# Slot-table store and its per-quad reloads moved from the SP and Pool queues to the Activation queue

A Trainium2 kernel in raw Bass, reviewed for correctness before it was run.

## The reference

~~~python
import jax, jax.numpy as jnp
from jax import lax
import numpy as np
D_MODEL = 1024
BATCH = 1
SEQ = 512
DEPTH = 1
DEC_BATCH = 8
DEC_SEQ = 1
PAST_LEN = 2048
PAGE_SIZE = 128
MIX_WIDTH = D_MODEL
N_ATT_HEADS = 8
QK_NOPE = 64
QK_ROPE = 32
V_HEAD = 64
ATT_WIDTH = N_ATT_HEADS * V_HEAD
Q_LORA = 384
KV_LORA = 256
ROPE_THETA = 10000.0
SM_SCALE = (QK_NOPE + QK_ROPE) ** -0.5
REC_WIDTH = MIX_WIDTH - ATT_WIDTH
REC_BLOCKS = 8
REC_BLOCK_W = REC_WIDTH // REC_BLOCKS
CONV_W = 4
LRU_C = 8.0
N_GROUPS = 4
EXPERTS_PER_GROUP = 8
N_EXPERTS = N_GROUPS * EXPERTS_PER_GROUP
TOP_K = 2
D_EXPERT = 256
Q_BLOCK = 128
ALPHA = (2.0 * DEPTH) ** 0.25
BETA = (8.0 * DEPTH) ** -0.25
LN_EPS = 1e-5
RMS_EPS = 1e-6
NEG_INF = -1e30
IN_WIDTH = Q_LORA + KV_LORA + QK_ROPE + 2 * REC_WIDTH
_SPLITS = (Q_LORA, Q_LORA + KV_LORA, Q_LORA + KV_LORA + QK_ROPE, Q_LORA + KV_LORA + QK_ROPE + REC_WIDTH)
kernel_name = "hymba_mla_rglru_hmoe_deepnorm_step"
def _rmsnorm(x, g):
    xf = x.astype(jnp.float32)
    y = xf * lax.rsqrt(jnp.mean(xf * xf, axis=-1, keepdims=True) + RMS_EPS)
    return (y * g.astype(jnp.float32)).astype(x.dtype)
def _layernorm(x, g, b):
    xf = x.astype(jnp.float32)
    mu = jnp.mean(xf, axis=-1, keepdims=True)
    xc = xf - mu
    var = jnp.mean(xc * xc, axis=-1, keepdims=True)
    return (xc * lax.rsqrt(var + LN_EPS) * g.astype(jnp.float32) + b.astype(jnp.float32)).astype(x.dtype)
def _rope_tables(pos):
    half = QK_ROPE // 2
    inv = ROPE_THETA ** (-(jnp.arange(half, dtype=jnp.float32) * 2.0 / QK_ROPE))
    ang = pos.astype(jnp.float32)[:, None] * inv[None, :]
    return jnp.cos(ang), jnp.sin(ang)
def _rope(x, cos, sin):
    x1, x2 = jnp.split(x.astype(jnp.float32), 2, axis=-1)
    return jnp.concatenate([x1 * cos - x2 * sin, x2 * cos + x1 * sin], axis=-1).astype(x.dtype)
def _project(x, pos, w_in, q_norm_g, w_uq, kv_norm_g):
    z = jnp.einsum('btd,de->bte', x, w_in)
    q_lat, kv_lat, k_pe, rec_x, rec_gate = jnp.split(z, _SPLITS, axis=-1)
    q = jnp.einsum('btq,qhe->bthe', _rmsnorm(q_lat, q_norm_g), w_uq)
    q_nope, q_pe = q[..., :QK_NOPE], q[..., QK_NOPE:]
    cos, sin = _rope_tables(pos)
    q_pe = _rope(q_pe, cos[None, :, None, :], sin[None, :, None, :])
    k_pe = _rope(k_pe, cos[None], sin[None])
    c_kv = _rmsnorm(kv_lat, kv_norm_g)
    return q_nope, q_pe, c_kv, k_pe, rec_x, rec_gate
def _mla_prompt(q_nope, q_pe, c_kv, k_pe, w_uk, w_uv):
    B, S = c_kv.shape[0], c_kv.shape[1]
    k_nope = jnp.einsum('bsc,chn->bshn', c_kv, w_uk)
    v = jnp.einsum('bsc,chv->bshv', c_kv, w_uv)
    nb = S // Q_BLOCK
    qn = q_nope.reshape(B, nb, Q_BLOCK, N_ATT_HEADS, QK_NOPE).transpose(1, 0, 2, 3, 4)
    qp = q_pe.reshape(B, nb, Q_BLOCK, N_ATT_HEADS, QK_ROPE).transpose(1, 0, 2, 3, 4)
    kpos = jnp.arange(S)
    def block(args):
        qn_b, qp_b, i = args
        s = (jnp.einsum('bqhn,bkhn->bhqk', qn_b, k_nope)
             + jnp.einsum('bqhr,bkr->bhqk', qp_b, k_pe)).astype(jnp.float32) * SM_SCALE
        qpos = i * Q_BLOCK + jnp.arange(Q_BLOCK)
        s = jnp.where(kpos[None, :] <= qpos[:, None], s, NEG_INF)
        p = jax.nn.softmax(s, axis=-1).astype(v.dtype)
        return jnp.einsum('bhqk,bkhv->bqhv', p, v)
    o = lax.map(block, (qn, qp, jnp.arange(nb)))
    return o.transpose(1, 0, 2, 3, 4).reshape(B, S, N_ATT_HEADS * V_HEAD)
def _mla_sample(q_nope, q_pe, c_new, kpe_new, cache_kv_latent, cache_k_rope, page_table, w_uk, w_uv):
    Bd, T = c_new.shape[0], c_new.shape[1]
    c_past = cache_kv_latent[page_table].reshape(Bd, -1, KV_LORA)
    kpe_past = cache_k_rope[page_table].reshape(Bd, -1, QK_ROPE)
    P = c_past.shape[1]
    q_lat = jnp.einsum('bthn,chn->bthc', q_nope, w_uk)
    s_past = (jnp.einsum('bthc,bpc->bhtp', q_lat, c_past)
              + jnp.einsum('bthr,bpr->bhtp', q_pe, kpe_past)).astype(jnp.float32)
    s_new = (jnp.einsum('bthc,buc->bhtu', q_lat, c_new)
             + jnp.einsum('bthr,bur->bhtu', q_pe, kpe_new)).astype(jnp.float32)
    causal = jnp.arange(T)[None, :] <= jnp.arange(T)[:, None]
    s_new = jnp.where(causal, s_new, NEG_INF)
    p = jax.nn.softmax(jnp.concatenate([s_past, s_new], axis=-1) * SM_SCALE, axis=-1)
    p_past = p[..., :P].astype(c_past.dtype)
    p_new = p[..., P:].astype(c_new.dtype)
    o_lat = (jnp.einsum('bhtp,bpc->bthc', p_past, c_past)
             + jnp.einsum('bhtu,buc->bthc', p_new, c_new))
    o = jnp.einsum('bthc,chv->bthv', o_lat, w_uv)
    return o.reshape(Bd, T, N_ATT_HEADS * V_HEAD)
def _rglru_block(rec_x, rec_gate, conv_state, h0, conv_w, conv_b, w_rg, b_rg, w_ig, b_ig, lru_lambda):
    B, T = rec_x.shape[0], rec_x.shape[1]
    xp = jnp.concatenate([conv_state.astype(rec_x.dtype), rec_x], axis=1)
    xc = conv_b + sum(xp[:, k:k + T] * conv_w[k] for k in range(CONV_W))
    new_conv = xp[:, T:]
    xb = xc.reshape(B, T, REC_BLOCKS, REC_BLOCK_W)
    r = jax.nn.sigmoid((jnp.einsum('btnd,nde->btne', xb, w_rg).reshape(B, T, REC_WIDTH) + b_rg).astype(jnp.float32))
    i = jax.nn.sigmoid((jnp.einsum('btnd,nde->btne', xb, w_ig).reshape(B, T, REC_WIDTH) + b_ig).astype(jnp.float32))
    log_a = -LRU_C * jax.nn.softplus(-lru_lambda.astype(jnp.float32)) * r
    a = jnp.exp(log_a)
    u = jnp.sqrt(-jnp.expm1(2.0 * log_a)) * (i * xc.astype(jnp.float32))
    def step(h, au):
        a_t, u_t = au
        h = a_t * h + u_t
        return h, h
    h_last, hs = lax.scan(step, h0.astype(jnp.float32), (jnp.swapaxes(a, 0, 1), jnp.swapaxes(u, 0, 1)))
    y = jnp.swapaxes(hs, 0, 1) * jax.nn.gelu(rec_gate.astype(jnp.float32))
    return y.astype(rec_x.dtype), new_conv, h_last.astype(h0.dtype)
def _hier_moe(x, w_group, b_group, w_expert, b_expert, w_gate_up, w_down):
    B, T, D = x.shape
    xt = x.reshape(B * T, D)
    n = xt.shape[0]
    rows = jnp.arange(n)
    g_logits = jnp.einsum('nd,dg->ng', xt, w_group).astype(jnp.float32)
    g_prob = jax.nn.softmax(g_logits, axis=-1)
    g_sel = jnp.argmax(g_logits + b_group.astype(jnp.float32), axis=-1)
    e_logits = jnp.einsum('nd,de->ne', xt, w_expert).astype(jnp.float32).reshape(n, N_GROUPS, EXPERTS_PER_GROUP)
    e_sel = e_logits[rows, g_sel]
    e_bias = b_expert.astype(jnp.float32).reshape(N_GROUPS, EXPERTS_PER_GROUP)[g_sel]
    _, top_i = lax.top_k(e_sel + e_bias, TOP_K)
    top_p = jax.nn.softmax(jnp.take_along_axis(e_sel, top_i, axis=-1), axis=-1)
    gates_k = g_prob[rows, g_sel][:, None] * top_p
    expert_idx = g_sel[:, None] * EXPERTS_PER_GROUP + top_i
    gate = jnp.sum(jax.nn.one_hot(expert_idx, N_EXPERTS, dtype=jnp.float32) * gates_k[..., None], axis=1)
    y = jnp.zeros((n, D), jnp.float32)
    for e in range(N_EXPERTS):
        gu = xt @ w_gate_up[e]
        h = jax.nn.silu(gu[:, :D_EXPERT]) * gu[:, D_EXPERT:]
        y = y + gate[:, e:e + 1] * (h @ w_down[e]).astype(jnp.float32)
    return y.astype(x.dtype).reshape(B, T, D)
def _merge_and_ffn(x, att_o, rec_o, att_out_g, rec_out_g, w_out, ln1_g, ln1_b,
                   w_group, b_group, w_expert, b_expert, w_gate_up, w_down, ln2_g, ln2_b):
    mixed = jnp.concatenate([_rmsnorm(att_o, att_out_g), _rmsnorm(rec_o, rec_out_g)], axis=-1)
    mix = jnp.einsum('bte,ed->btd', mixed, w_out)
    x1 = _layernorm(ALPHA * x + mix, ln1_g, ln1_b)
    ffn = _hier_moe(x1, w_group, b_group, w_expert, b_expert, w_gate_up, w_down)
    return _layernorm(ALPHA * x1 + ffn, ln2_g, ln2_b)
def setup_inputs(seed: int = 0) -> dict:
    key = jax.random.key(seed)
    ks = jax.random.split(key, 40)
    f32 = jnp.float32
    n_pages = PAST_LEN // PAGE_SIZE
    n_used = DEC_BATCH * n_pages
    n_pool = (n_used * 5) // 4
    def nrm(k, shape, scale):
        return jax.random.normal(k, shape, f32) * scale
    u = jax.random.uniform(ks[19], (REC_WIDTH,), f32, 0.9, 0.999)
    a0 = u ** (1.0 / LRU_C)
    return {
        'x_prompt': nrm(ks[0], (BATCH, SEQ, D_MODEL), 1.0),
        'x_sample': nrm(ks[1], (DEC_BATCH, DEC_SEQ, D_MODEL), 1.0),
        'cache_kv_latent': nrm(ks[2], (n_pool, PAGE_SIZE, KV_LORA), 1.0),
        'cache_k_rope': nrm(ks[3], (n_pool, PAGE_SIZE, QK_ROPE), 1.0),
        'state_conv': nrm(ks[4], (DEC_BATCH, CONV_W - 1, REC_WIDTH), 1.0),
        'state_rec': nrm(ks[5], (DEC_BATCH, REC_WIDTH), 0.5),
        'page_table': jax.random.permutation(ks[6], n_pool)[:n_used].reshape(DEC_BATCH, n_pages).astype(jnp.int32),
        'w_in': nrm(ks[7], (D_MODEL, IN_WIDTH), D_MODEL ** -0.5),
        'q_norm_g': 1.0 + nrm(ks[8], (Q_LORA,), 0.01),
        'w_uq': nrm(ks[9], (Q_LORA, N_ATT_HEADS, QK_NOPE + QK_ROPE), Q_LORA ** -0.5),
        'kv_norm_g': 1.0 + nrm(ks[10], (KV_LORA,), 0.01),
        'w_uk': nrm(ks[11], (KV_LORA, N_ATT_HEADS, QK_NOPE), KV_LORA ** -0.5),
        'w_uv': nrm(ks[12], (KV_LORA, N_ATT_HEADS, V_HEAD), KV_LORA ** -0.5 * BETA),
        'conv_w': nrm(ks[13], (CONV_W, REC_WIDTH), CONV_W ** -0.5),
        'conv_b': nrm(ks[14], (REC_WIDTH,), 0.01),
        'w_rg': nrm(ks[15], (REC_BLOCKS, REC_BLOCK_W, REC_BLOCK_W), REC_BLOCK_W ** -0.5),
        'b_rg': nrm(ks[16], (REC_WIDTH,), 0.01),
        'w_ig': nrm(ks[17], (REC_BLOCKS, REC_BLOCK_W, REC_BLOCK_W), REC_BLOCK_W ** -0.5),
        'b_ig': nrm(ks[18], (REC_WIDTH,), 0.01),
        'lru_lambda': jnp.log(a0) - jnp.log1p(-a0),
        'att_out_g': 1.0 + nrm(ks[20], (ATT_WIDTH,), 0.01),
        'rec_out_g': 1.0 + nrm(ks[21], (REC_WIDTH,), 0.01),
        'w_out': nrm(ks[22], (MIX_WIDTH, D_MODEL), MIX_WIDTH ** -0.5 * BETA),
        'ln1_g': 1.0 + nrm(ks[23], (D_MODEL,), 0.01),
        'ln1_b': nrm(ks[24], (D_MODEL,), 0.01),
        'w_group': nrm(ks[25], (D_MODEL, N_GROUPS), D_MODEL ** -0.5),
        'b_group': nrm(ks[26], (N_GROUPS,), 0.01),
        'w_expert': nrm(ks[27], (D_MODEL, N_EXPERTS), D_MODEL ** -0.5),
        'b_expert': nrm(ks[28], (N_EXPERTS,), 0.01),
        'w_gate_up': nrm(ks[29], (N_EXPERTS, D_MODEL, 2 * D_EXPERT), D_MODEL ** -0.5 * BETA),
        'w_down': nrm(ks[30], (N_EXPERTS, D_EXPERT, D_MODEL), D_EXPERT ** -0.5 * BETA),
        'ln2_g': 1.0 + nrm(ks[31], (D_MODEL,), 0.01),
        'ln2_b': nrm(ks[32], (D_MODEL,), 0.01),
    }
def reference(x_prompt, x_sample, cache_kv_latent, cache_k_rope, state_conv, state_rec, page_table,
              w_in, q_norm_g, w_uq, kv_norm_g, w_uk, w_uv, conv_w, conv_b, w_rg, b_rg, w_ig, b_ig,
              lru_lambda, att_out_g, rec_out_g, w_out, ln1_g, ln1_b, w_group, b_group, w_expert,
              b_expert, w_gate_up, w_down, ln2_g, ln2_b):
    past_len = page_table.shape[1] * PAGE_SIZE
    y_p, y_s = x_prompt, x_sample
    for _layer in range(DEPTH):
        Bp, Sp = y_p.shape[0], y_p.shape[1]
        pos_p = jnp.arange(Sp, dtype=jnp.int32)
        qn, qp, c_p, kpe_p, rx, rg = _project(y_p, pos_p, w_in, q_norm_g, w_uq, kv_norm_g)
        att_p = _mla_prompt(qn, qp, c_p, kpe_p, w_uk, w_uv)
        conv0 = jnp.zeros((Bp, CONV_W - 1, REC_WIDTH), rx.dtype)
        h0 = jnp.zeros((Bp, REC_WIDTH), state_rec.dtype)
        rec_p, conv_p, h_p = _rglru_block(rx, rg, conv0, h0, conv_w, conv_b, w_rg, b_rg, w_ig, b_ig, lru_lambda)
        y_p = _merge_and_ffn(y_p, att_p, rec_p, att_out_g, rec_out_g, w_out, ln1_g, ln1_b,
                             w_group, b_group, w_expert, b_expert, w_gate_up, w_down, ln2_g, ln2_b)
        pos_s = past_len + jnp.arange(y_s.shape[1], dtype=jnp.int32)
        qn, qp, c_s, kpe_s, rx, rg = _project(y_s, pos_s, w_in, q_norm_g, w_uq, kv_norm_g)
        att_s = _mla_sample(qn, qp, c_s, kpe_s, cache_kv_latent, cache_k_rope, page_table, w_uk, w_uv)
        rec_s, conv_s, h_s = _rglru_block(rx, rg, state_conv, state_rec, conv_w, conv_b, w_rg, b_rg, w_ig, b_ig, lru_lambda)
        y_s = _merge_and_ffn(y_s, att_s, rec_s, att_out_g, rec_out_g, w_out, ln1_g, ln1_b,
                             w_group, b_group, w_expert, b_expert, w_gate_up, w_down, ln2_g, ln2_b)
    return (y_p, y_s, c_p, kpe_p, conv_p, h_p, c_s, kpe_s, conv_s, h_s)
_drawn_inputs = setup_inputs
def setup_inputs(seed=0):
    import zlib
    import numpy as np
    out = dict(_drawn_inputs(seed))
    spreads = {}
    factors = {'q_norm_g': 8.0,
     'kv_norm_g': 5.466,
     'b_rg': 8.0,
     'b_ig': 8.0,
     'att_out_g': 8.0,
     'rec_out_g': 8.0,
     'ln1_g': 5.433,
     'ln1_b': 5.234,
     'b_group': 29.81,
     'b_expert': 34.365,
     'ln2_g': 33.431,
     'ln2_b': 31.788}
    for name, (base, spread) in spreads.items():
        noise = np.random.default_rng([zlib.crc32(name.encode()), seed]).standard_normal(out[name].shape)
        drawn = base * np.exp(spread * noise) if base else spread * noise
        out[name] = __import__('jax').numpy.asarray(drawn.astype(out[name].dtype))
    for name, factor in factors.items():
        out[name] = (out[name] * factor).astype(out[name].dtype)
    return out
~~~

## The kernel before

This version passed the check below.

Parts that the change does not touch are left out, as marked.

~~~python
from contextlib import ExitStack
import numpy as np
import concourse.bass as bass
from concourse import mybir
ACT = mybir.ActivationFunctionType
ALU = mybir.AluOpType
AX_X = mybir.AxisListType.X
F32 = mybir.dt.float32
BF16 = mybir.dt.bfloat16
I32 = mybir.dt.int32
U32 = mybir.dt.uint32
P = 128
D = 1024
KD = D // P
SEQ = 512
DEC = 8
TOK = SEQ + DEC
HALF = TOK // 2
PAST, PAGE = 2048, 128
N_PAGES = PAST // PAGE
NH, NOPE, ROPE, VH = 8, 64, 32, 64
QL, KVL, REC = 384, 256, 512
KQ, KKV, KR = QL // P, KVL // P, REC // P
CONV = 4
NG, EPG, NE, DE = 4, 8, 32, 256
SM = float((NOPE + ROPE) ** -0.5)
ALPHA = float(2.0 ** 0.25)
LN_EPS, RMS_EPS = 1e-5, 1e-6
NEG = -1e30
TT = 5
ROWS = [P, P, P, P, DEC]
ORDER = [0, 1, 2, 4, 3]
SHIFT = SEQ // 2
CAP = 64
NPAIR = NE // 2
QUAD = 4
NQ = NPAIR // QUAD
MAXR = -(-TOK // CAP)
NF = 5
NV7 = 7
HALF_ID = TOK
FREE_SLOT = 2 * TOK
NOWHERE = 4096
HEAD, BODY = 3, 8
V_QG, V_KVG, V_CW, V_CB, V_BR, V_BI, V_LAM, V_AG, V_RG = 0, 3, 5, 21, 25, 29, 33, 37, 41
V_LG, V_LB = 45, 53
NV = 61
NL = NG + NE
U_RX, U_KV, U_KPE, U_Q, U_R, U_I, U_NQ, U_NKV, U_G, U_UQ, U_UK, U_V = 0, 4, 6, 7, 10, 14, 18, 19, 20, 24, 32, 36
N_UNITS = 40
CHUNK_OF = {**{U_RX + c: c for c in range(4)}, U_KV: 4, U_KV + 1: 5, U_Q: 6, U_Q + 1: 7, U_Q + 2: 8,
            **{U_G + c: 9 + c for c in range(4)}}
N_CHUNKS = 13
LAND_OF = [0, 1, 2, 3, 4, 5, 6, 6, 6, 7, 7, 7, 7]
W_X = N_CHUNKS * D + KD * 64
W_SLOT = KD * 2 * DE + 2 * D
W_LEN = 3 * W_SLOT
CB = 16 * (KVL + ROPE)
NB, SB = 2, DEC // 2
NC = KVL // 32 + 1
O_UQ, O_UK, O_UV, O_UKT, O_GATE = 0, 3072, 4096, 5120, 7168
O_LEN = KD * D
S_QH, S_KH, S_V, S_ATT, S_REC, S_XC, S_XP, S_TMP = 0, 4160, 8256, 10304, 12384, 14464, 16544, 18624
S_QZ, S_KVZ, S_RQ, S_RKV, S_KPE = 20184, 21744, 22784, 23304, 23824
S_LEN = 24344
S_SQ0 = S_KH
S_T, S_QS, S_QLT = S_XC, 18560, S_TMP + 2 * TOK
S_P, S_PT = [19136, 20416], [21744, 23024]
S_QQ = S_ATT + 1040
S_X1, S_UV2 = 0, 8192
S_SQR, S_SQA = 5120, [7168, 7680, 19136, 19648]
S_RT = 9280
S_X1T = 5120
S_WR, S_TB, S_SS = 23768, 21696, S_RKV
S_YB, S_LNG = 7168, 3 * D
S_SLOT = S_ATT
S_E = S_SLOT + 2 * W_SLOT
S_TAB = S_E + 1536
S_XG = [5120, 6144, 0, D, S_RT] + [S_SLOT + D * n for n in range(3)]
S_YO = [S_SLOT + 3 * D, 2 * D, S_SLOT + 4 * D]
OFF = [0, 128, 384, 768]
POFF = [0, 512, 896, 1152]
# ... lines 83 to 86 left out
def nth(it, n, per=1, by=1, add=0):
    if isinstance(it, tuple):
        return it[0] * (by // per) + (n // per * by + add)
    v = n // per * by + add
    return v if it is None else it * (BODY // per * by) + v
def hymba_step(nc, xT, x_tok, kv_cache, rope_cache, conv_st, rec_st, page_rep, lane, w_in, w_kpe, w_uq, w_uk,
               w_uv, w_ukT, vecs, gates, cs_tab, w_out, w_router, r_bias, lns, ids, count, w_gu, w_dn,
               y_out, ckv_out, kpe_out, conv_p_out, rec_p_out, conv_s_out, rec_s_out):
    x1_rows = nc.dram_tensor("x1_rows", (TOK, D), F32, kind="Internal").ap()
    first_rows = nc.dram_tensor("first_rows", (TOK, D), F32, kind="Internal").ap()
    slot_table = nc.dram_tensor("slot_table", (MAXR * NQ * P, NF * QUAD), F32, kind="Internal").ap()
    kv_rows = kv_cache.rearrange("n (c j) e -> (n c) (j e)", c=8)
    rope_rows = rope_cache.rearrange("n (c j) e -> (n c) (j e)", c=8)
    with ExitStack() as ctx:
        def sb(name, shape, dt=F32):
            return ctx.enter_context(nc.sbuf_tensor(name, shape, dt))
        def sem(name):
            return ctx.enter_context(nc.semaphore(name))
        ps = ctx.enter_context(nc.psum_tensor("ps", [P, 8, 512], F32))
# ... lines 106 to 108 left out
        def part(arena, at, *dims):
            n = int(np.prod(dims))
            v = arena[:, at:at + n]
            if len(dims) == 2:
# ... lines 113 to 159 left out
        rounds = sb("rounds", [P, 2], I32)
        rows_at = sb("rows_at", [P, 2, QUAD])
        known = sb("known", [P, 2, NF - 1, QUAD])
        xTv = part(arena_w, W_X, KD, TOK)
        w_chunk = [part(arena_w, c * D, KD, P) for c in range(N_CHUNKS)]
# ... lines 165 to 180 left out
        T = [part(arena_s, S_T + SB * 512 * n, SB, 512) for n in range(2)]
# ... lines 182 to 196 left out
        facts = part(arena_s, S_RT, NV7, NPAIR)
        table = part(arena_s, S_TAB, NQ, NF, QUAD)
        first_at = part(arena_s, S_TAB + NF * NPAIR, NPAIR).bitcast(I32)
        turn_i = part(arena_s, S_RT + 260, 2, TT).bitcast(I32)
        turn_f, far = part(arena_s, S_RT + 270, 2, TT), part(arena_s, S_RT + 280, 2, TT)
# ... lines 202 to 234 left out
        dn_landed = [sem(f"dn_landed{q}") for q in range(3)]
        slots_ready, slots_ps, table_ready, table_stored, facts_ready, facts_ps = (sem(n) for n in (
            "slots_ready", "slots_ps", "table_ready", "table_stored", "facts_ready", "facts_ps"))
        gathered = [sem(f"gathered{b}") for b in range(4)]
        scattered, yo_landed = ([sem(f"{n}{b}") for b in range(2)] for n in ("scattered", "yo_landed"))
        yo_landed.append(sem("yo_landed2"))
        out_landed, rows_set, rows_at_landed, known_landed = (sem(n) for n in (
            "out_landed", "rows_set", "rows_at_landed", "known_landed"))
        x1_stored = sem("x1_stored")
        outs_stored = sem("outs_stored")
# ... lines 245 to 284 left out
        def other(it, n):
            return 2 if isinstance(it, tuple) and n == NPAIR - 1 else n % 2
        def landed(eng, s, n=1):
            eng.wait_ge(s, 16 * n)
        def logit_bank(m):
            return ps[:, 6, 0:NL] if m < 2 else ps[:, m % 2, 0:NL]
        def rotation(eng, n):
            if n >= 2:
# ... lines 293 to 295 left out
        def _(sp):
# ... lines 297 to 330 left out
            sp.dma_start(uv2, w_uv.rearrange("p (k n) -> p k n", k=KKV)).then_inc(uv2_landed, 16)
            sp.wait_ge(sums_ps, 1)
            sp.dma_start(arena_s[:, S_WR:S_WR + KD * 2 * NL], w_router).then_inc(ln1_landed, 16)
            def gate_up(j, e):
                sp.dma_start(gu_flat[j], w_gu[e].rearrange("o p n -> p (o n)")).then_inc(gu_landed[j // 2], 16)
            def down(j, e):
                sp.dma_start(dn_flat[j], w_dn[e].rearrange("o p n -> p (o n)")).then_inc(dn_landed[j // 2], 16)
            def store_x1(n):
                t = ORDER[n]
                sp.wait_ge(ln_norm, n + 1)
                sp.dma_start(x1_rows[P * t:P * t + ROWS[t], :], x1[0:ROWS[t], t, :]).then_inc(x1_stored, 16)
            store_x1(0)
            sp.wait_ge(op_done, NB)
            for j in (0, 1):
                gate_up(j, slice(j, j + 1))
            for j in (0, 1):
                down(j, slice(j, j + 1))
            gate_up(2, slice(2, 3))
            down(2, slice(2, 3))
            store_x1(1)
            store_x1(2)
            sp.wait_ge(dec_mixed, 1)
            gate_up(5, slice(5, 6))
            down(5, slice(5, 6))
            store_x1(3)
            sp.wait_ge(o_done, 16)
            gate_up(3, slice(3, 4))
            down(3, slice(3, 4))
            store_x1(4)
            gate_up(4, slice(4, 5))
            down(4, slice(4, 5))
            landed(sp, x1_stored, TT)
            sp.dma_start(lng, lns[0:2].partition_broadcast(P)).then_inc(ln1_landed, 16)
            sp.dma_start(lng2, lns[2:4].partition_broadcast(P)).then_inc(ln1_landed, 16)
            sp.wait_ge(routed, 1)
            n_rounds = sp.value_load(rounds[0:1, 0:1], min_val=1, max_val=MAXR)
            past = sp.value_load(rounds[0:1, 1:2], min_val=0, max_val=(MAXR - 1) * NPAIR)
            with sp.Fori(0, n_rounds) as it:
                sp.wait_ge(table_ready, it + 1)
                sp.dma_start(slot_table[bass.ds(it * (NQ * P), NQ * P), :].rearrange("(q p) w -> p q w", p=P),
                             table.rearrange("p q f n -> p q (f n)")).then_inc(table_stored, 16)
            def refill(q, e, used):
                sp.wait_ge(gu_ps, used)
                for n in range(2):
                    gate_up(2 * q + n, slice(e + n, e + n + 1) if isinstance(e, int) else bass.ds(e + n, 1))
                sp.wait_ge(dn_ps, used)
                for n in range(2):
                    down(2 * q + n, slice(e + n, e + n + 1) if isinstance(e, int) else bass.ds(e + n, 1))
            refill(0, 6, 1)
            refill(1, 8, 2)
            with sp.Fori(0, n_rounds * (NE // 4) - 3) as it:
                refill(0, (it * 4 + 10) % NE, it * 2 + 4)
                refill(1, (it * 4 + 12) % NE, it * 2 + 5)
            refill(0, NE - 2, past + (NPAIR - 2))
            landed(sp, outs_stored, 6)
        def turned(eng, copy, h, j):
            eng.wait_ge(t_done, 4 * h + 4 - j)
            if h < 2:
                landed(eng, outs_stored, 6)
            if h >= 2:
                eng.wait_ge(pv_done, h // 2)
            r, cols = turn_no(h, j), (4 - j) * P
            copy(PTb[h % 2][:, POFF[j]:POFF[j] + cols], ps[:, 6 + r % 2, 0:cols]).then_inc(rot_out[r % 2], 1)
        @block.tensor
        def _(pe):
            mm = nc.tensor.matmul
            def unit(u, lhs, rhs, ks, rows=slice(0, P)):
                if u >= 4:
                    pe.wait_ge(evac[u % 4], u // 4)
                b = 2 * (u % 4)
                for k in range(ks):
                    if u == 0 and k % 2 == 0:
                        landed(pe, x_landed[k // 2])
                    for n in range(2):
                        last = mm(ps[rows, b + n, 0:HALF], lhs(k), rhs(k)[:, n * HALF:(n + 1) * HALF],
                                  start=(k == 0), stop=(k == ks - 1))
                last.then_inc(unit_done, 1)
            def project(u):
# ... lines 409 to 501 left out
            def cache_values(b):
                pe.wait_ge(pt_dve, 3 * b + 2)
                mm(ps[:, 0, 0:KVL], wmT, cn, start=True, stop=False, skip_group_check=True)
                for j in range(16):
                    if j == 0 or j == 8:
                        pe.wait_ge(pt_act, 2 * b + j // 8 + 1)
                    if j == 12:
# ... lines 509 to 606 left out
            def project_out(m, w):
# ... lines 608 to 611 left out
                for k in range(KR):
                    last = mm(ps[:, 4 + w, :], (attT if w == 0 else recT)[:, k, t * P:(t + 1) * P],
                              wo[:, KR * w + k, n * 512:(n + 1) * 512], start=(k == 0), stop=(k == KR - 1))
                last.then_inc(o_done, 1)
            def mix_sums():
                b = rotation(pe, pv_no(NH // 2 - 1) + 1)
                for k in range(KR):
# ... lines 619 to 623 left out
                    for g in range(4):
                        w, half = g // 2, g % 2
                        last = mm(ps[32 * g:32 * g + 32, b, 0:SHIFT], ones[:, 0:32],
                                  (sqa[k] if w == 0 else sqr[:, k, :])[:, SHIFT * half:SHIFT * (half + 1)],
                                  start=(k == 0), stop=(k == KR - 1))
                last.then_inc(sums_ps, 1)
# ... lines 630 to 635 left out
            def turn_x1(m):
                t = ORDER[m]
                if t < 4:
                    pe.wait_ge(o_out, 4 * t + 4)
                else:
                    pe.wait_ge(dec_mixed, 1)
                if m == 0:
                    pe.wait_ge(sums_act, 2)
                    pe.wait_ge(router_dve, 2)
                if m > 0:
                    pe.wait_ge(x1T_act, m)
                    pe.wait_ge(x1T_dve, m)
                if m == 1 or m == 2:
                    pe.wait_ge(lg_out, m)
                n = ROWS[t]
# ... lines 651 to 683 left out
            def decode_project():
                for k in range(KR):
                    for g in range(4):
                        w, n = g // 2, g % 2
                        last = mm(ps[32 * g:32 * g + DEC, 1, :], (attT if w == 0 else recT)[:, k, SEQ:TOK],
                                  wo[:, KR * w + k, n * 512:(n + 1) * 512], start=(k == 0), stop=(k == KR - 1))
                last.then_inc(decode_ps, 1)
# ... lines 691 to 735 left out
            def ranks(t, qs):
                for q in qs:
                    last = mm(ps[:, 2, t * NE:(t + 1) * NE], (trib if q == t else onesb)[:, :], ohb[:, q, :],
                              start=(q == 0), stop=(q == t))
                return last
# ... lines 741 to 782 left out
            def products(it, n, last_pair=False):
                q, slots = n % 2, n if n < HEAD else (n - HEAD) % 2
                landed_count = 32 if n < HEAD else nth(it, n - HEAD, 2, 32, 64) if not isinstance(it, tuple) else \
                    it[0] * 16 + ((n - HEAD) // 2 * 32 + 64)
                pe.wait_ge(xt_sb, nth(it, n, add=1))
# ... lines 788 to 793 left out
                last.then_inc(gu_ps, 1)
                if not last_pair:
                    turn_tokens(it, n + 1)
                return slots, landed_count
# ... lines 798 to 814 left out
            pe.wait_ge(routed, 1)
            n_rounds = pe.value_load(rounds[0:1, 0:1], min_val=1, max_val=MAXR)
            past = pe.value_load(rounds[0:1, 1:2], min_val=0, max_val=(MAXR - 1) * NPAIR)
            pe.wait_ge(facts_ready, 1)
            with pe.Fori(0, n_rounds) as it:
                pe.wait_ge(slots_ready, it + 2)
                slot_numbers(range(TT), ps[:, 7, NV7 * NPAIR:NV7 * NPAIR + NE])
                slot_facts().then_inc(facts_ps, 1)
            experts(None, 0, *first)
            for n in range(1, HEAD):
                experts(None, n, *products(None, n))
            with pe.Fori(0, n_rounds * 2 - 1) as it:
                for n in range(HEAD, HEAD + BODY):
                    experts(it, n, *products(it, n))
            for n in range(HEAD + BODY, NPAIR):
                experts((past,), n, *products((past,), n, n == NPAIR - 1))
        @block.scalar
        def _(act):
# ... lines 833 to 878 left out
            for n, (u, dst, width) in enumerate(((U_NQ, rq, QL), (U_NKV, rkv, KVL))):
                act.wait_ge(unit_done, u + 1)
                if n == 0:
                    act.wait_ge(kpe_done, 1)
                s2 = SM * SM if n == 0 else 1.0
                fn(dst.rearrange("p (a b) -> p a b", a=2), pair(u), ACT.Sqrt, bias=eps[:, 2 - 2 * n:3 - 2 * n],
                   scale=1.0 / (width * s2)).then_inc(evac[u % 4], 1)
# ... lines 886 to 1009 left out
            act.wait_ge(decode_ps, 3)
            for g in range(4):
                last = nc.scalar.copy(tb[g // 2][0:DEC, (g % 2) * 512:(g % 2 + 1) * 512], ps[32 * g:32 * g + DEC, 1, :])
            last.then_inc(decode_act, 1)
            for m in range(2, TT):
                root1(m)
                x1T_out(m)
                norm1(m)
            def tokens_out(it, n):
                act.wait_ge(xt_ps, nth(it, n, add=1))
                if n > 0:
                    act.wait_ge(gu_ps, nth(it, n))
                for k in range(KD // 2, KD):
                    last = fn(xgT[:, k, :], ps[:, k // 4, (k % 4) * P:(k % 4 + 1) * P], ACT.Identity,
                              bias=vec[:, V_LB + k:V_LB + k + 1], scale=vec[:, V_LG + k:V_LG + k + 1])
                last.then_inc(xt_act, 1)
            act.wait_ge(route_dve, 3)
            fn(rt_t[:, :, 0:NG], rt_t[:, :, 0:NG], ACT.Exp).then_inc(route_act, 1)
            act.wait_ge(route_dve, 4)
            fn(rs[:, 6:8, :], rs[:, 6:8, :], ACT.Exp).then_inc(route_act, 1)
            tokens_out(None, 0)
            def hidden(it, n, last_pair=False):
                act.wait_ge(gu_ps, nth(it, n, add=1))
                fn(sg, ps[:, 2 + n % 2, 0:DE], ACT.Silu).then_inc(silu_done, 1)
                if not last_pair:
                    tokens_out(it, n + 1)
                act.wait_ge(ht_ps, nth(it, n, add=1))
                nc.scalar.copy(hT, ps[:, 4, 0:2 * P].rearrange("p (f n) -> p f n", f=2)).then_inc(ht_sb, 1)
            def own_out(it, n):
                act.wait_ge(dn_ps, nth(it, n, add=1))
                if n >= 2:
                    act.wait_ge(scattered[n % 2], nth(it, n, 2, 16))
                    act.wait_ge(own_added, nth(it, n - 1))
                nc.scalar.copy(yb[n % 2].rearrange("p (a b) -> p a b", a=2), ps[:, 5:7, :]).then_inc(ya_done, 1)
            def root(it, n):
                act.wait_ge(mean_done, nth(it, n, add=1))
                fn(stat[:, 2:3], stat[:, 1:2], ACT.Sqrt, bias=eps[:, 1:2]).then_inc(root_done, 1)
            act.wait_ge(routed, 1)
            n_rounds = act.value_load(rounds[0:1, 0:1], min_val=1, max_val=MAXR)
            for n in range(HEAD):
                hidden(None, n)
                if n == 0:
                    act.wait_ge(slots_ready, n_rounds + 2)
                own_out(None, n)
                if n >= 2:
                    root(None, n - 2)
            past = act.value_load(rounds[0:1, 1:2], min_val=0, max_val=(MAXR - 1) * NPAIR)
            with act.Fori(0, n_rounds * 2 - 1) as it:
                for n in range(HEAD, HEAD + BODY):
                    hidden(it, n)
                    own_out(it, n)
                    root(it, n - 2)
            for n in range(HEAD + BODY, NPAIR - 1):
                hidden((past,), n)
                own_out((past,), n)
                root((past,), n - 2)
            root((past,), NPAIR - 3)
            hidden((past,), NPAIR - 1, True)
            root((past,), NPAIR - 2)
            root((past,), NPAIR - 1)
        @block.vector
        def _(dve):
            steps = [0]
            def step(ins):
                steps[0] += 1
                ins.then_inc(dve_step, 1)
            def settle():
                dve.wait_ge(dve_step, steps[0])
            def link(ins):
                step(ins)
                settle()
            V = nc.vector
            tt, ts, stt = V.tensor_tensor, V.tensor_scalar, V.scalar_tensor_tensor
            V.memset(ones[:, :], 1.0).then_inc(ones_ready, 1)
            step(V.memset(eps[:, 0:1], RMS_EPS))
            step(V.memset(eps[:, 1:2], LN_EPS))
            step(V.memset(eps[:, 2:3], RMS_EPS / (SM * SM)))
            step(V.memset(eps[:, 3:4], RMS_EPS * ALPHA * ALPHA))
            step(V.memset(eps[:, 4:5], LN_EPS / (ALPHA * ALPHA)))
            step(V.memset(xp[:, :, 0:3], 0.0))
            landed(dve, params_landed, 3)
            lam_in = vec[:, V_LAM:V_LAM + KR]
            link(ts(lam[:, 0, :], lam_in, -1.0, None, ALU.mult))
            link(tt(lam[:, 2, :], lam[:, 0, :], lam_in, ALU.max))
            ts(lam[:, 0, :], lam[:, 2, :], -1.0, None, ALU.mult).then_inc(lam_ready, 1)
            dve.wait_ge(sp_exp, 1)
            link(ts(lam[:, 2, :], lam[:, 1, :], 2.0, None, ALU.add))
            link(V.reciprocal(lam[:, 2, :], lam[:, 2, :]))
            link(tt(lam[:, 2, :], lam[:, 1, :], lam[:, 2, :], ALU.mult))
            link(tt(lam[:, 3, :], lam[:, 2, :], lam[:, 2, :], ALU.mult))
            link(V.memset(lam[:, 4, :], 1.0 / 17))
            for n in range(15, 0, -2):
                link(tt(lam[:, 4, :], lam[:, 4, :], lam[:, 3, :], ALU.mult))
                link(ts(lam[:, 4, :], lam[:, 4, :], 1.0 / n, None, ALU.add))
# ... lines 1104 to 1182 left out
            def transposed(b, c):
# ... lines 1184 to 1188 left out
                for half in range(2):
# ... lines 1190 to 1193 left out
                    if c < NC - 1:
                        src = bufs[:, u, 0:16 * KVL].rearrange("p s (j x) -> p s j x", j=16)[:, :, :, 32 * c:32 * c + 32]
                    else:
                        src = bufs[:, u, 16 * KVL:CB].rearrange("p s (j x) -> p s j x", j=16)
                    last = V.transpose(T[n % 2][:, u, :].rearrange("p s (j x) -> p s j x", j=16), src)
                    if half == 0:
                        step(last)
# ... lines 1201 to 1546 left out
            def slot_tables():
                dve.wait_ge(routed, 1)
                n_rounds = dve.value_load(rounds[0:1, 0:1], min_val=1, max_val=MAXR)
                numbers = ps[:, 7, NV7 * NPAIR:NV7 * NPAIR + NE]
                hi, lo = numbers[:, 0:NPAIR], numbers[:, NPAIR:NE]
                quads = lambda x: x.rearrange("p (q n) -> p q n", q=NQ)
                table_i = table.bitcast(I32)
                with dve.Fori(0, n_rounds) as it:
                    def after(k):
                        dve.wait_ge(table_step, it * 13 + k)
# ... lines 1557 to 1565 left out
                    for n in range(2):
                        tt(table[:, :, 3 + n, :], quads(facts[:, 1 + 3 * n, :]), quads(facts[:, 3 + 3 * n, :]), ALU.add).then_inc(table_step, 1)
                    after(8)
                    tt(work[:, 2, :], work[:, 2, :], work[:, 3, :], ALU.add).then_inc(table_step, 1)
# ... lines 1570 to 1573 left out
                    stt(table_i[:, :, 1, :], quads(facts[:, 0, :]), float(NOWHERE), table_i[:, :, 0, :], ALU.mult, ALU.add).then_inc(table_step, 1)
                    tt(table_i[:, :, 2, :], quads(work[:, 3, :]), table_i[:, :, 0, :], ALU.add).then_inc(table_ready, 1)
                    ts(rank, rank, -float(CAP), None, ALU.add).then_inc(table_step, 1)
                    after(13)
                    mark_slots(0, TT).then_inc(slots_ready, 1)
                    dve.wait_ge(table_stored, it * 16 + 16)
                    V.memset(stat[:, 2:3], 0.0)
                return n_rounds
            def hidden(it, n):
                dve.wait_ge(silu_done, nth(it, n, add=1))
# ... lines 1584 to 1589 left out
            def own_part(it, n, last_pair=False):
                x, g = xg[ring(n)], known[:, n // QUAD % 2, 2, n % QUAD:n % QUAD + 1]
                dve.wait_ge(known_landed, nth(it, n, QUAD, 16, 16))
                dve.wait_ge(res_ready, nth(it, n, add=1))
                if last_pair:
                    dve.wait_ge(dn_ps, nth(it, n, add=1))
                    y = ps[:, 5:7, :]
                    x = x.rearrange("p (a b) -> p a b", a=2)
                else:
                    dve.wait_ge(ya_done, nth(it, n, add=1))
                    y = yb[n % 2]
                stt(x, y, g, x, ALU.mult, ALU.add).then_inc(own_added, 1)
            def finish(it, n):
                x = xg[ring(n)]
                dve.wait_ge(own_added, nth(it, n, add=1))
                if n > 0:
                    dve.wait_ge(yo_landed[other(it, n)], 16 if other(it, n) == 2 else nth(it, n + 1, 2, 16))
                    stt(x, yo[other(it, n)], known[:, n // QUAD % 2, 3, n % QUAD:n % QUAD + 1], x, ALU.mult, ALU.add).then_inc(other_added, 1)
                    dve.wait_ge(other_added, nth(it, n))
                    dve.wait_ge(mean_done, nth(it, n))
# ... lines 1610 to 1631 left out
            tokens_out(None, 1)
            n_rounds = slot_tables()
            past = dve.value_load(rounds[0:1, 1:2], min_val=0, max_val=(MAXR - 1) * NPAIR)
            landed(dve, ln1_landed, 3)
            residual(None, 0)
            residual(None, 1)
            own_part(None, 0)
            for n in range(1, HEAD):
                pair_step(None, n)
            with dve.Fori(0, n_rounds * 2 - 1) as it:
                for n in range(HEAD, HEAD + BODY):
                    pair_step(it, n)
            for n in range(HEAD + BODY, NPAIR - 1):
                pair_step((past,), n)
            finish((past,), NPAIR - 3)
            hidden((past,), NPAIR - 1)
            finish((past,), NPAIR - 2)
            own_part((past,), NPAIR - 1, True)
            finish((past,), NPAIR - 1)
        @block.gpsimd
        def _(pool):
            G = nc.gpsimd
# ... lines 1654 to 1696 left out
            def fetch(s):
                i = s % SB
                for rows, dst in ((kv_rows, bufs[:, i, 0:16 * KVL]), (rope_rows, bufs[:, i, 16 * KVL:CB])):
                    G.indirect_dma_start(out=dst, out_offset=None, in_=rows,
                                         in_offset=bass.IndirectOffsetOnAxis(ap=pages[:, s:s + 1], axis=0)).then_inc(cache_landed[i], 16)
            fetch(0)
            fetch(1)
# ... lines 1704 to 1729 left out
            def normal(h, i):
                pool.wait_ge(lrec_done, 2 * h + (1 if i >= 2 else 2))
                pr = Pb[h % 2][:, OFF[i]:OFF[i] + P * (i + 1)]
                G.tensor_scalar(pr, pr, lrec[:, h % 2, i:i + 1], 1.0, ALU.mult, ALU.mult).then_inc(p_done, 1)
# ... lines 1734 to 1740 left out
                if h == 3:
                    fetch(7)
                normal(h, 1)
                normal(h, 0)
                if h == 1:
                    pool.wait_ge(op_done, 1)
                    fetch(4)
                if h == 2:
                    fetch(6)
                if h == 4:
                    landed(pool, wo_landed)
                    step(gains(4))
                    step(gains(5))
                if h == 5:
                    step(gains(6))
                    gains(7).then_inc(wo_scaled, 1)
                if h == 6:
                    step(gains(0))
                    step(gains(1))
                if h == 7:
                    step(gains(2))
                    gains(3).then_inc(wo_scaled, 1)
            landed(pool, x1_stored, TT)
            def fixed():
                pool.wait_ge(routed, 1)
            counts = [ctx.enter_context(pool.register(f"count{k}")) for k in range(3)]
            def number(*values):
                for k, value in enumerate(values):
                    if not isinstance(value, int):
                        pool.reg_mov(counts[k], value)
                return [value if isinstance(value, int) else counts[k] for k, value in enumerate(values)]
            def gather_rows(n, at):
                G.indirect_dma_start(out=xg[ring(n)], out_offset=None, in_=x1_rows,
                                     in_offset=bass.IndirectOffsetOnAxis(ap=at, axis=0),
                                     bounds_check=TOK - 1, oob_is_err=False).then_inc(gathered[n % 4], 16)
            def place(f, n):
                return known.bitcast(I32)[:, n // QUAD % 2, f, n % QUAD:n % QUAD + 1]
            def load_rows_at(it, n):
                k = nth(it, n, QUAD)
                src = slot_table[k * P:(k + 1) * P, :] if isinstance(k, int) else slot_table[bass.ds(k * P, P), :]
                G.dma_start(rows_at[:, n // QUAD % 2, :], src[:, 0:QUAD]).then_inc(rows_at_landed, 16)
            def load_known(it, n):
                k = n_rounds * NQ + (n // QUAD - NQ) if isinstance(it, tuple) else nth(it, n, QUAD)
                src = slot_table[k * P:(k + 1) * P, :] if isinstance(k, int) else slot_table[bass.ds(k * P, P), :]
                G.dma_start(known[:, n // QUAD % 2, :, :].rearrange("p f n -> p (f n)"), src[:, QUAD:NF * QUAD]).then_inc(known_landed, 16)
            def scatter_own(it, n):
                there, copied = number(nth(it, n, QUAD, 16, 16), nth(it, n, add=1))
                fixed()
                pool.wait_ge(known_landed, there)
                pool.wait_ge(ya_done, copied)
                G.indirect_dma_start(out=first_rows, out_offset=bass.IndirectOffsetOnAxis(ap=place(0, n), axis=0),
                                     in_=yb[n % 2], in_offset=None, bounds_check=TOK - 1,
                                     oob_is_err=False).then_inc(scattered[n % 2], 16)
            def gather_other(it, n):
                there, before = number(nth(it, n, QUAD, 16, 16), nth(it, n - 1, 2, 16, 16))
                fixed()
                pool.wait_ge(known_landed, there)
                pool.wait_ge(scattered[(n - 1) % 2], before)
                G.indirect_dma_start(out=yo[other(it, n)], out_offset=None, in_=first_rows,
                                     in_offset=bass.IndirectOffsetOnAxis(ap=place(1, n), axis=0),
                                     bounds_check=TOK - 1, oob_is_err=False).then_inc(yo_landed[other(it, n)], 16)
            def scatter_out(it, n):
                ready, = number(nth(it, n, add=1))
                fixed()
                pool.wait_ge(out_ready, ready)
                G.indirect_dma_start(out=y_out, out_offset=bass.IndirectOffsetOnAxis(ap=place(1, n), axis=0),
                                     in_=xg[ring(n)], in_offset=None, bounds_check=TOK - 1,
                                     oob_is_err=False).then_inc(out_landed, 16)
            def pair_step(it, n):
                scatter_own(it, n)
                if n >= 3:
                    outs, = number(nth(it, n - 2, 1, 16))
                    fixed()
                    pool.wait_ge(out_landed, outs)
                if n >= 2:
                    scatter_out(it, n - 2)
                if n >= 1:
                    gather_other(it, n)
                if n == 1:
                    pool.wait_ge(dn_ps, HEAD)
                if n < HEAD:
                    gather_rows(n + 4, first_at[:, n + 4:n + 5])
                elif not isinstance(it, tuple) or n + 4 < NPAIR:
                    there, = number(nth(it, n, QUAD, 16, 16))
                    fixed()
                    pool.wait_ge(rows_at_landed, there)
                    gather_rows(n + 4, rows_at.bitcast(I32)[:, (n + 4) // QUAD % 2, n % QUAD:n % QUAD + 1])
                if n % QUAD == QUAD - 1:
                    if not isinstance(it, tuple):
                        load_rows_at(it, n + 5)
                    if not isinstance(it, tuple) or n + 1 < NPAIR:
                        load_known(it, n + 1)
            pool.wait_ge(first_ready, 1)
            for n in range(4):
                gather_rows(n, first_at[:, n:n + 1])
            pool.wait_ge(routed, 1)
            n_rounds = pool.value_load(rounds[0:1, 0:1], min_val=1, max_val=MAXR)
            past = pool.value_load(rounds[0:1, 1:2], min_val=0, max_val=(MAXR - 1) * NPAIR)
            stored, = number(n_rounds * 16)
            fixed()
            pool.wait_ge(table_stored, stored)
            load_rows_at(None, 4)
            load_known(None, 0)
            landed(pool, rows_set)
            for n in range(HEAD):
                pair_step(None, n)
            with pool.Fori(0, n_rounds * 2 - 1) as it:
                for n in range(HEAD, HEAD + BODY):
                    pair_step(it, n)
            for n in range(HEAD + BODY, NPAIR - 1):
                pair_step((past,), n)
            n = NPAIR - 1
            gather_other((past,), n)
            for k in range(3):
                scatter_out((past,), n - 2 + k)
            fixed()
            landed(pool, out_landed, n_rounds * NPAIR)
def _lay_out(i):
    f = np.float32
    c = np.ascontiguousarray
    x_tok = np.concatenate([i["x_prompt"].reshape(SEQ, D), i["x_sample"].reshape(DEC, D)], 0)
    def chunks(w, n):
        return w.reshape(n, P, -1).transpose(1, 0, 2)
    w_in = i["w_in"]
    a = QL + KVL
    order = [a + ROPE + P * n for n in range(4)] + [QL, QL + P] + [P * n for n in range(3)] + \
            [a + ROPE + REC + P * n for n in range(4)]
    w_in13 = np.stack([chunks(w_in[:, o:o + P], KD).reshape(P, -1) for o in order])
    hr = ROPE // 2
    kp = w_in[:, a:a + ROPE]
    w_kpe = chunks(np.concatenate([kp, kp[:, hr:], kp[:, :hr]], 1), KD).reshape(P, -1)
    uq = i["w_uq"]
    uq = np.concatenate([uq, uq[:, :, NOPE + hr:], uq[:, :, NOPE:NOPE + hr]], 2)
    w_uq = chunks(uq.reshape(QL, NH * P), KQ).reshape(P, -1)
    w_uk = chunks(i["w_uk"].reshape(KVL, -1), KKV).reshape(P, -1)
    w_uv = chunks(i["w_uv"].reshape(KVL, -1), KKV).reshape(P, -1)
    w_ukT = i["w_uk"].transpose(2, 1, 0).reshape(NOPE, -1)
    cols = lambda v: v.reshape(-1, P).T
    vecs = np.concatenate([cols(i["q_norm_g"]), cols(i["kv_norm_g"]),
                           i["conv_w"].reshape(CONV, KR, P).transpose(2, 1, 0).reshape(P, -1), cols(i["conv_b"]),
# ... lines 1881 to 1892 left out
    pairs = np.arange(NE).reshape(2, -1).T.ravel()
    number = np.arange(P)[:, None] + P * np.array(ORDER)[None, :] + 1
    number = np.concatenate([number, number + HALF_ID], 1)
    return {
        "xT": x_tok.T.reshape(KD, P, TOK).transpose(1, 0, 2), "x_tok": x_tok,
# ... lines 1898 to 1907 left out
        "lns": np.stack([i["ln1_g"], i["ln1_b"], i["ln2_g"], i["ln2_b"]]),
        "ids": np.stack([number // CAP, number % CAP, number - 1], 2).astype(f),
        "count": np.arange(CAP, dtype=f),
        "w_gu": i["w_gate_up"][pairs].reshape(NE, KD, P, 2 * DE).transpose(0, 2, 1, 3).reshape(NE, P, -1),
        "w_dn": i["w_down"][pairs].reshape(NE, DE // P, P, D).transpose(0, 2, 1, 3).reshape(NE, P, -1),
    }, c
_OUTS = {"y": (TOK, D), "ckv": (P, KKV, TOK), "kpe": (ROPE, TOK), "conv_p": (P, KR, CONV - 1), "rec_p": (P, KR),
         "conv_s": (P, KR, CONV - 1, DEC), "rec_s": (P, KR, DEC)}
def kernel(**inputs):
    import concourse.bacc as _bacc
    from concourse.bass_utils import run_bass_kernel_spmd as _run
    laid, c = _lay_out({k: np.asarray(v) for k, v in inputs.items()})
    nc = _bacc.Bacc("TRN2", target_bir_lowering=False, num_devices=1)
    arrays, args = {}, []
    for name, a in laid.items():
        a = c(a)
        arrays["in_" + name] = a
        args.append(nc.dram_tensor("in_" + name, a.shape, mybir.dt.from_np(a.dtype), kind="ExternalInput").ap())
    for name, shape in _OUTS.items():
        args.append(nc.dram_tensor("out_" + name, shape, F32, kind="ExternalOutput").ap())
# ... lines 1928 to 1940 left out
~~~

## The change

The slot table for the expert pairs was written to DRAM by SP and read back in groups of four pairs by Pool. The change gives the store and both readbacks, `load_known` and `load_rows_at`, to the scalar engine. SP can then start its weight refills at once, and Pool only issues indirect transfers. The Pool-side ordering on buffer reuse is replaced by an Activation wait on `out_landed`.

~~~diff
--- before.py
+++ after.py
@@ -364,12 +364,8 @@
             sp.dma_start(lng2, lns[2:4].partition_broadcast(P)).then_inc(ln1_landed, 16)
             sp.wait_ge(routed, 1)
             n_rounds = sp.value_load(rounds[0:1, 0:1], min_val=1, max_val=MAXR)
             past = sp.value_load(rounds[0:1, 1:2], min_val=0, max_val=(MAXR - 1) * NPAIR)
-            with sp.Fori(0, n_rounds) as it:
-                sp.wait_ge(table_ready, it + 1)
-                sp.dma_start(slot_table[bass.ds(it * (NQ * P), NQ * P), :].rearrange("(q p) w -> p q w", p=P),
-                             table.rearrange("p q f n -> p q (f n)")).then_inc(table_stored, 16)
             def refill(q, e, used):
                 sp.wait_ge(gu_ps, used)
                 for n in range(2):
                     gate_up(2 * q + n, slice(e + n, e + n + 1) if isinstance(e, int) else bass.ds(e + n, 1))
@@ -1043,27 +1039,50 @@
                 nc.scalar.copy(yb[n % 2].rearrange("p (a b) -> p a b", a=2), ps[:, 5:7, :]).then_inc(ya_done, 1)
             def root(it, n):
                 act.wait_ge(mean_done, nth(it, n, add=1))
                 fn(stat[:, 2:3], stat[:, 1:2], ACT.Sqrt, bias=eps[:, 1:2]).then_inc(root_done, 1)
+            def load_rows_at(it, n):
+                k = nth(it, n, QUAD)
+                src = slot_table[k * P:(k + 1) * P, :] if isinstance(k, int) else slot_table[bass.ds(k * P, P), :]
+                act.dma_start(rows_at[:, n // QUAD % 2, :], src[:, 0:QUAD]).then_inc(rows_at_landed, 16)
+            def load_known(it, n):
+                k = n_rounds * NQ + (n // QUAD - NQ) if isinstance(it, tuple) else nth(it, n, QUAD)
+                src = slot_table[k * P:(k + 1) * P, :] if isinstance(k, int) else slot_table[bass.ds(k * P, P), :]
+                act.dma_start(known[:, n // QUAD % 2, :, :].rearrange("p f n -> p (f n)"), src[:, QUAD:NF * QUAD]).then_inc(known_landed, 16)
             act.wait_ge(routed, 1)
             n_rounds = act.value_load(rounds[0:1, 0:1], min_val=1, max_val=MAXR)
             for n in range(HEAD):
                 hidden(None, n)
                 if n == 0:
+                    with act.Fori(0, n_rounds) as it:
+                        act.wait_ge(table_ready, it + 1)
+                        act.dma_start(slot_table[bass.ds(it * (NQ * P), NQ * P), :].rearrange("(q p) w -> p q w", p=P),
+                                      table.rearrange("p q f n -> p q (f n)")).then_inc(table_stored, 16)
                     act.wait_ge(slots_ready, n_rounds + 2)
                 own_out(None, n)
+                if n == 0:
+                    act.wait_ge(table_stored, n_rounds * 16)
+                    load_known(None, 0)
+                    load_rows_at(None, 4)
                 if n >= 2:
                     root(None, n - 2)
             past = act.value_load(rounds[0:1, 1:2], min_val=0, max_val=(MAXR - 1) * NPAIR)
             with act.Fori(0, n_rounds * 2 - 1) as it:
                 for n in range(HEAD, HEAD + BODY):
                     hidden(it, n)
                     own_out(it, n)
                     root(it, n - 2)
+                    if n % QUAD == QUAD - 1:
+                        act.wait_ge(out_landed, nth(it, n - 2, 1, 16))
+                        load_known(it, n + 1)
+                        load_rows_at(it, n + 5)
             for n in range(HEAD + BODY, NPAIR - 1):
                 hidden((past,), n)
                 own_out((past,), n)
                 root((past,), n - 2)
+                if n % QUAD == QUAD - 1:
+                    act.wait_ge(out_landed, nth((past,), n - 2, 1, 16))
+                    load_known((past,), n + 1)
             root((past,), NPAIR - 3)
             hidden((past,), NPAIR - 1, True)
             root((past,), NPAIR - 2)
             root((past,), NPAIR - 1)
@@ -1774,16 +1793,8 @@
                                      in_offset=bass.IndirectOffsetOnAxis(ap=at, axis=0),
                                      bounds_check=TOK - 1, oob_is_err=False).then_inc(gathered[n % 4], 16)
             def place(f, n):
                 return known.bitcast(I32)[:, n // QUAD % 2, f, n % QUAD:n % QUAD + 1]
-            def load_rows_at(it, n):
-                k = nth(it, n, QUAD)
-                src = slot_table[k * P:(k + 1) * P, :] if isinstance(k, int) else slot_table[bass.ds(k * P, P), :]
-                G.dma_start(rows_at[:, n // QUAD % 2, :], src[:, 0:QUAD]).then_inc(rows_at_landed, 16)
-            def load_known(it, n):
-                k = n_rounds * NQ + (n // QUAD - NQ) if isinstance(it, tuple) else nth(it, n, QUAD)
-                src = slot_table[k * P:(k + 1) * P, :] if isinstance(k, int) else slot_table[bass.ds(k * P, P), :]
-                G.dma_start(known[:, n // QUAD % 2, :, :].rearrange("p f n -> p (f n)"), src[:, QUAD:NF * QUAD]).then_inc(known_landed, 16)
             def scatter_own(it, n):
                 there, copied = number(nth(it, n, QUAD, 16, 16), nth(it, n, add=1))
                 fixed()
                 pool.wait_ge(known_landed, there)
@@ -1824,24 +1835,14 @@
                     there, = number(nth(it, n, QUAD, 16, 16))
                     fixed()
                     pool.wait_ge(rows_at_landed, there)
                     gather_rows(n + 4, rows_at.bitcast(I32)[:, (n + 4) // QUAD % 2, n % QUAD:n % QUAD + 1])
-                if n % QUAD == QUAD - 1:
-                    if not isinstance(it, tuple):
-                        load_rows_at(it, n + 5)
-                    if not isinstance(it, tuple) or n + 1 < NPAIR:
-                        load_known(it, n + 1)
             pool.wait_ge(first_ready, 1)
             for n in range(4):
                 gather_rows(n, first_at[:, n:n + 1])
             pool.wait_ge(routed, 1)
             n_rounds = pool.value_load(rounds[0:1, 0:1], min_val=1, max_val=MAXR)
             past = pool.value_load(rounds[0:1, 1:2], min_val=0, max_val=(MAXR - 1) * NPAIR)
-            stored, = number(n_rounds * 16)
-            fixed()
-            pool.wait_ge(table_stored, stored)
-            load_rows_at(None, 4)
-            load_known(None, 0)
             landed(pool, rows_set)
             for n in range(HEAD):
                 pair_step(None, n)
             with pool.Fori(0, n_rounds * 2 - 1) as it:
~~~

## The check

The check is the build for the chip, then a run in the instruction-level simulator with its race detector on. The run must end, and the outputs must be finite and agree with the reference within bounds. The ways it can end:

A. it passes
B. a data race: two accesses to the same memory (SBUF, PSUM or DRAM) that nothing orders, a PSUM bank conflict among them
C. a semaphore race: a wait that different increments can meet, or an increment or clear that is not ordered with a wait and can change what the wait sees
D. deadlock or hang: instructions wait on each other for ever, whether the build finds the cycle, the simulator stops, or the run times out
E. NaN or inf turns up in an output or on the way
F. wrong values: finite, but they differ from the reference by more than the check allows
G. a read of memory that was never written or still holds another tile's data, or an access out of bounds
H. the build refuses the kernel: no space, an operand or instruction that the hardware rules do not allow, or a check of the builder such as low-precision accumulation
I. the chip stops the program with an error

## The review, before the run

**Store and DVE handshake.** ACT waits `table_ready >= it + 1` and stores. DVE waits `table_stored >= it * 16 + 16` before it rewrites `table`. One store is in flight at a time. ACT waits `n_rounds * 16` before reading `slot_table`. Safe.

**Progress of the table loop.** The store now follows ACT's `hidden(None, 0)`, which needs `ht_ps >= 1`. PE's `experts(None, 0, *first)` comes after its own round loop, which waits `slots_ready >= it + 2`. ACT's wait for `n_rounds + 2` implies two increments before the DVE loop.
- One round: PE needs only those two.
- Two rounds: PE needs 3. DVE posts that before its first `table_stored` wait.
- Three rounds: PE needs 4. DVE posts that only after the first store, which waits for PE, so the kernel hangs.

Three rounds need more than 128 tokens on one expert. There are 1040 assignments over 32 experts, about 33 each, so one or two rounds are expected.

**Removed Pool wait.** `gather_rows(4)` lands on `S_RT`, where `facts` lived. `scatter_own(0)` comes first and waits `known_landed >= 16`. ACT loads `known` only after `table_stored`, so the old order holds transitively.

**`known` reuse.** At n = 4q+3 ACT overwrites the slot of quad q-1. It first waits `out_landed >= 16*(n-2)`, so pairs up to n-3 are out. Pool waits for the earlier outputs before each loop `scatter_out`, so this count is unambiguous. DVE's `finish`, the own scatter and the other gather of pair n-4 all precede it. `load_known(4)` follows `scatter_out(0)`, behind Pool's first `known_landed` wait, so these loads never overlap.

**`rows_at` data reuse.** The last reader of the slot being overwritten is `gather_rows(n)`. ACT's `hidden(n)` depends on that gather through PE. Safe.

**`rows_at_landed` counts.** The loads are quad 1 (prologue), then quad 2 at n=3, quad 3 at n=7, and so on, each adding 16. Pool waits `nth(it, n, QUAD, 16, 16)`: 16 at n=3, 32 for n=4..7. Totals agree, and with one round end at 48.

The doubtful part is how many loads may be in flight. For q >= 1, Pool waits for the previous load at step 4q. ACT's `out_landed` wait covers `scatter_out(4q)`, issued at Pool step 4q+2, so the earlier load has landed.

For q = 0 this fails. Steps 0..2 use `first_at`, so Pool first waits on `rows_at_landed` at step 3. ACT at n=3, first trip, waits only `out_landed >= 16`, which is `scatter_out(0)` from Pool step 2. The other ACT waits there (`scattered[1] >= 16`, `own_added >= 2`, `mean_done` for pair 1) reach back no later than Pool step 2.

So `load_rows_at(it, 8)` can be issued with nothing showing that `load_rows_at(None, 4)` has landed. Both add 16 to one semaphore, and Pool's `>= 16` can be met by either or a mixture. The Trainium skill's page "DMA: Bandwidth & Descriptors" says completion is not FIFO per issuing engine, and warns of this with two transfers on one semaphore. The shared ACT queue is no cure.

In the old code, Pool waited for 16 at step 3 before issuing the next load. Elsewhere the kernel splits semaphores per buffer (`gathered`, `scattered`, `gu_landed`) or waits for the whole batch (`x1_stored`). The likely gap in simulated time is long, so values should be right; the risk is the detector's ordering check.

**Steady-state progress.** At the end of step n, ACT waits for pair n-3's output. It has already issued all that Pool step n-1 needs from ACT, `root(n-3)`, `own_out(n-1)` and the earlier `known` and `rows_at` loads among it. No cycle.

**Indices and build.** Readback indices stop at `4*n_rounds - 1`, inside `slot_table`. Tail `load_known((past,), 12)` picks the last quad. Plain copies on the ACT queue are legal. Numerics and PSUM banks are unchanged. SP's earlier refills still wait on `gu_ps` and `dn_ps`.

Least trusted: the first-trip `load_rows_at(it, n + 5)` on ACT at n=3 against Pool's first `rows_at_landed` wait.

Chances: A 31%, B 6%, C 49%, D 9%, E 1%, F 2%, G 1%, H 1%, I 0%.

Forecast: C

## The result

The version failed with a semaphore race.

~~~text
SemaphoreRace: Pool (I-5214) waits for semaphore $150 rows_at_landed >= 16, which can be met by Activation (I-3005) (incremented it to 16) and also by Activation (I-3102) (incremented it to 32): on hardware the wait may pass after either.
~~~

## The repair

A later version passed the same check. Against the failing version:

~~~diff
--- before.py
+++ after.py
@@ -1067,26 +1067,29 @@
                     root(None, n - 2)
             past = act.value_load(rounds[0:1, 1:2], min_val=0, max_val=(MAXR - 1) * NPAIR)
             with act.Fori(0, n_rounds * 2 - 1) as it:
                 for n in range(HEAD, HEAD + BODY):
                     hidden(it, n)
                     own_out(it, n)
                     root(it, n - 2)
                     if n % QUAD == QUAD - 1:
                         act.wait_ge(out_landed, nth(it, n - 2, 1, 16))
+                        act.wait_ge(known_landed, nth(it, n, QUAD, 16, 16))
+                        act.wait_ge(rows_at_landed, nth(it, n, QUAD, 16, 16))
                         load_known(it, n + 1)
                         load_rows_at(it, n + 5)
             for n in range(HEAD + BODY, NPAIR - 1):
                 hidden((past,), n)
                 own_out((past,), n)
                 root((past,), n - 2)
                 if n % QUAD == QUAD - 1:
                     act.wait_ge(out_landed, nth((past,), n - 2, 1, 16))
+                    act.wait_ge(known_landed, nth((past,), n, QUAD, 16, 16))
                     load_known((past,), n + 1)
             root((past,), NPAIR - 3)
             hidden((past,), NPAIR - 1, True)
             root((past,), NPAIR - 2)
             root((past,), NPAIR - 1)
         @block.vector
         def _(dve):
             steps = [0]
             def step(ins):
~~~

## Which parts matter

Each of these was run through the same check:

- only the part of the repair at lines 1076 to 1076 (from `load_known(it, n + 1)`) of the failing version: passed the check
- only the part of the repair at lines 1084 to 1084 (from `load_known((past,), n + 1)`) of the failing version: failed with a semaphore race, as before

## Why

**The fault.** The prologue issues `load_rows_at(None, 4)` on ACT, which brings `rows_at_landed` from 0 to 16. The next load on that semaphore is `load_rows_at(it, n + 5)` at n=3 of the first trip, which brings it to 32. Nothing makes the second wait until the first has landed.

**The wait in the message.** Pool's wait is `pool.wait_ge(rows_at_landed, there)`, with `there` from `nth(it, n, QUAD, 16, 16)`, that is `it*32 + n//4*16 + 16`. Steps 0 to 2 take the branch `if n < HEAD` and do not wait. Step n=3 at it=0 waits for 16, n=4 to 7 for 32, and n=8 to 10 for 48. So the only wait for 16 is the one at n=3, first trip, and the two increments in the message are the prologue load (to 16) and the first load in the loop (to 32).

**What ACT knows by then.** Before its second load ACT runs `hidden`, `own_out` and `root` at n=3, then waits `out_landed >= nth(it, 1, 1, 16)`, which is 16. That is the completion of `scatter_out(0)`, issued in Pool step 2. The other waits reach back no later: `scattered[1] >= 16` is `scatter_own(1)`, and `mean_done >= 2` needs `gather_other(1)`. Pool's first look at `rows_at_landed` is in step 3. ACT may therefore issue the second load while the first is not known to have landed, and while Pool's wait for 16 is still pending. Either load's increments can satisfy that wait.

**Why the old code was ordered.** Pool itself waited for 16 in step 3 and issued the next load at the end of the same step. Moving the load to ACT dropped that program order, and at n=3 of the first trip the `out_landed` wait does not reach back to that wait for 16.

**Why only the first load in the loop.** From the second load in the loop on, ACT's `out_landed` wait shows that the load before it has landed. At n=7 it waits for 80, which is `scatter_out(4)` from Pool step 6, after the wait for 32 in step 4. The next trip's n=3 is covered the same way by the wait for 48.

**The repair.** The insertion before `load_known(it, n + 1)` passed alone. The insertion before `load_known((past,), n + 1)` alone failed as before, so it has nothing to do with this fault.

Within the first insertion, the line that works by the argument above is `act.wait_ge(rows_at_landed, nth(it, n, QUAD, 16, 16))`. ACT now sees 16 before it issues the load to 32, so only the prologue load can have produced that 16. This is a real cure: it orders the two transfers. It adds no cycle, since the load it waits for is already issued.

The `known_landed` line beside it looks redundant. `load_known(it, 4)` follows `scatter_out(0)`, which follows Pool's own wait `known_landed >= 16` in `scatter_own(0)`. The two lines were not run apart, so this split is reasoning, not a result (not run).

**Not settled.** The review's argument that three rounds would hang rests on lines that the repair leaves unchanged. No result shown tests it (not run).

## On a chip

Possibly: the skill's page "DMA: Bandwidth & Descriptors" says that two transfers in flight on one semaphore can pass a wait before the earlier has fully landed, and that completion is not FIFO per issuing engine. Pool would then start `gather_rows(7)` with some row numbers of `rows_at` not yet loaded. The code puts ACT's `hidden` and `own_out` of three pairs between the two loads, so it should be rare; no chip run is shown.

## The review in hindsight

The review forecast C and named the exact pair of loads and the Pool wait. The deciding step was to ask which engine had observed the first load before the second was issued: "Steps 0..2 use `first_at`, so Pool first waits on `rows_at_landed` at step 3", set against ACT's wait of 16 on `out_landed`, "which is `scatter_out(0)` from Pool step 2". It did not stop at the matching totals, 16 and 32, and it did not treat the shared ACT queue as an order.

Its claim that the `known` loads never overlap uses the same method and is not contradicted by the message, which names only `rows_at_landed`. The run with the first insertion alone passed without an added wait before `load_known((past,), n + 1)`, which fits the claim for that load. Both runs that passed added a `known_landed` wait inside the loop, so no run shows the claim separately for the loads there.

## What to carry to other kernels

When a DMA moves from the engine that consumes its data to another engine, look for the waits that the old engine made before issuing it; their program order disappears with the move. For each wait that counts only some of the loads sharing its semaphore, show that the issuer has observed the full count of those loads, directly or through a chain, before it issues the next one beyond them. Check the first trip separately: a chain that holds in steady state can be missing while a prologue takes another branch. Matching totals and a shared queue are no substitute.
